# A change to a kernel

A Trainium2 kernel in raw Bass. Each change is traced through the code before it is run; then its result is given, and at the end why.

## The inputs

From the reference program:

~~~python
D_MODEL = 1024
BATCH = 1
SEQ = 512
DEPTH = 1
DEC_BATCH = 8
DEC_SEQ = 1
PAST_LEN = 256
PAGE_SIZE = 128
A_HEADS = 4
A_DQK = 64
A_DV = 2 * A_DQK
A_WIDTH = A_HEADS * A_DV
B_HEADS = 4
B_DH = 64
B_WIDTH = B_HEADS * B_DH
DILATED_GROUPS = ((128, 1), (512, 4), (2048, 16))
N_GROUPS = 3
N_MEM = 256
M_HEADS = 4
M_DH = 64
M_WIDTH = M_HEADS * M_DH
N_BRANCH = 3
Q_BLOCK = 128
RMS_EPS = 1e-6
NEG_INF = -1e30
IN_SPLIT_SIZES = (A_HEADS * 2 * A_DQK, A_HEADS * 2 * A_DQK, A_WIDTH, A_WIDTH,
                  N_GROUPS * 3 * B_WIDTH, B_WIDTH, M_WIDTH, M_WIDTH, N_BRANCH * D_MODEL)
IN_WIDTH = sum(IN_SPLIT_SIZES)
IN_SPLIT_POINTS = tuple(int(v) for v in np.cumsum(IN_SPLIT_SIZES)[:-1])
kernel_name = 'hybrid_diffattn_dilated_memory_decode_step'
~~~

The reference program's inputs, by name, type and shape:

~~~text
x_prompt: float32 [1, 512, 1024]
x_sample: float32 [8, 1, 1024]
mem_prompt: float32 [1, 256, 1024]
cache_diff_kv: float32 [1, 20, 128, 2, 4, 128]
page_table: int32 [8, 2]
cache_win1_kv: float32 [1, 8, 128, 2, 4, 64]
cache_win2_kv: float32 [1, 8, 256, 2, 4, 64]
cache_win3_kv: float32 [1, 8, 256, 2, 4, 64]
cache_mem_kv: float32 [1, 8, 256, 2, 4, 64]
g_norm: float32 [1, 1024]
w_in: float32 [1, 1024, 8192]
g_mem: float32 [1, 1024]
w_mem_kv: float32 [1, 1024, 512]
lambda_q1: float32 [1, 64]
lambda_k1: float32 [1, 64]
lambda_q2: float32 [1, 64]
lambda_k2: float32 [1, 64]
g_subln: float32 [1, 128]
w_proj_a: float32 [1, 512, 1024]
w_proj_b: float32 [1, 256, 1024]
w_proj_m: float32 [1, 256, 1024]
w_out: float32 [1, 1024, 1024]
g_final: float32 [1024]
~~~

## The kernel

This version passes the check below. Parts that the changes do not touch are left out, as marked.

~~~python
from contextlib import ExitStack
import numpy as np
import concourse.bass as bass
from concourse import mybir
D = 1024
T = 512
NS = 8
TT = T + NS
HALF = TT // 2
KT = D // 128
NMEM = 256
CW = 256
# ... lines 13 to 15 left out
QT = T // 128
# ... lines 17 to 32 left out
def build_kernel(nc, ins, outs):
# ... lines 34 to 37 left out
    PARTS = chunk_sequence()
    SEQ = sum(PARTS, [])
    N_A, N_SECOND, N_BM, N_THIRD, N_OUT = (sum(map(len, PARTS[:i])) for i in range(1, 6))
# ... lines 41 to 72 left out
    with ctx:
        def sb(name, shape, dt=f32, where=ctx):
            return where.enter_context(nc.sbuf_tensor(name, shape, dt))
        def sem(name):
            return ctx.enter_context(nc.semaphore(name))
# ... lines 78 to 96 left out
        stage = sb("stage", [128, 2, 512], f32, early)
# ... lines 98 to 125 left out
        narrow = sb("narrow", [128, 2, 512], f32, early)
# ... lines 127 to 151 left out
        sc = {"A": [work[:, 1024 * i:1024 * i + 1024] for i in range(3)] + [prod[:, :]],
              "B": [work[:, 768 * i:768 * i + 768] for i in range(3)]}
        pt = {"A": [work[:, 3072 + 512 * i:3584 + 512 * i] for i in range(2)],
# ... lines 155 to 157 left out
        slim_rows = [narrow, ring[:, 1, :, :]]
# ... lines 159 to 204 left out
        ps = [ctx.enter_context(nc.psum_tensor(f"ps{i}", [128, 1024], f32)) for i in range(2)]
        pt_bank = ctx.enter_context(nc.psum_tensor("pt_bank", [128, 512], f32))
        po_bank = ctx.enter_context(nc.psum_tensor("po_bank", [128, 512], f32))
        bank = [ps[0][:, 0:512], ps[0][:, 512:1024], ps[1][:, 0:512], ps[1][:, 512:1024],
# ... lines 209 to 214 left out
        s_const = sem("const_loaded")
        s_ident = sem("ident_loaded")
        s_gain = [sem(f"gain_loaded{i}") for i in range(2)]
        s_vn = sem("new_values_kept")
        s_ob = sem("o_bm_gated")
        s_biasa = sem("bias_a_loaded")
        s_biasb = sem("bias_b_loaded")
        s_xin = [sem(f"x_loaded{i}") for i in range(7)]
        s_init = sem("init_done")
        s_fold = sem("fold_built")
        s_dv = sem("dve_step")
        s_sq = sem("x_squared")
        s_std = sem("x_std")
        s_xn = sem("x_normed")
        s_xt = sem("x_transposed")
        s_xh = sem("x_hi")
        s_xl = sem("x_lo")
        s_pj = sem("proj_done")
        s_ev = sem("proj_evacuated")
# ... lines 234 to 240 stand in the diff
        s_bm = sem("biased_max")
        s_nm = sem("neg_max")
        s_ex = sem("exps")
        s_cb = sem("probs")
        s_T = sem("probs_transposed")
        s_te = sem("probsT_copied")
        s_pv = sem("pv_done")
        s_oe = sem("o_evacuated")
        s_lexp = sem("lambda_exp")
        s_lsum = sem("lambda_sum")
        s_lam = sem("lambda_and_its_spread")
        s_osq = sem("o_squared")
        s_ov = sem("o_var")
        s_ostd = sem("o_std")
        s_orc = sem("o_rstd")
        s_orh = sem("o_rstd_hi")
        s_orl = sem("o_rstd_lo")
        s_obc = sem("o_rstd_bc")
        s_oa = sem("o_a_done")
# ... lines 260 to 270 left out
        s_sev = sem("samples_probsT_copied")
# ... lines 272 to 308 left out
        def pj_of(u):
            return pj[0] if U0[N_BM] <= u < U0[N_THIRD] else pj[u % 2]
        def sole_bank(u):
            return U0[N_BM] <= u <= U0[N_THIRD]
        U0 = [0]
        for kind, _ in SEQ:
            U0.append(U0[-1] + units_of(kind))
        def ev_of(key):
            return U0[POS[key] + 1]
        JOBS = []
        def job(need, rows, srcs, stores, copies):
            JOBS.append((POS[need], rows, srcs, stores, copies))
        def tok(ap, t):
            return ap[:, 128 * t:128 * t + (128 if t < 4 else NS)]
        for t in range(2):
            job(("mem", 1), 128, [kmT[:, 0, 128 * t:128 * t + 128], kmT[:, 1, 128 * t:128 * t + 128],
# ... lines 325 to 327 left out
        for t in range(5):
            dst = diff_p[128 * t:128 * t + 128, 1, :] if t < 4 else diff_s[:, 1, :]
            job(("in", 5), 128 if t < 4 else NS, [tok(vT[:, h, :], t) for h in range(4)],
                [(dst, 0, 512)], [(v_a[:, t, :], 0, 512)] if t < 4 else [])
        for t in range(5):
            dst = diff_p[128 * t:128 * t + 128, 0, :] if t < 4 else diff_s[:, 0, :]
            job(("in", 3), 128 if t < 4 else NS, [tok(kaT[:, h, :], t) for h in range(4)],
                [(dst, 0, 512)], [])
        J_A = len(JOBS)
        job(("in", 17), NS, [tok(qaT[:, h, :], 4) for h in range(4)], [(q_rows[:, 0:512], 0, 512)], [])
        J_QA = len(JOBS)
        job(("in", 18), NS, [tok(qmT[:, h, :], 4) for h in range(2)], [(q_rows[:, 512:768], 0, 256)], [])
        J_QM = len(JOBS)
        for g in range(3):
            job(("in", 8 + 3 * g), NS, [tok(qbT[:, g, h, :], 4) for h in range(2)],
                [(q_rows[:, 768 + 256 * g:1024 + 256 * g], 0, 256)], [])
        J_QB = len(JOBS)
        J_G = []
        for g in range(3):
            vt = [vT[:, (2 * g) % 4 + h, :] for h in range(2)]
            need = ("in", 9 + 3 * g)
            for t in range(4):
                if g == 0 and t < 3:
                    job(need, 128, [tok(v, t) for v in vt], [], [(v_b[:, 0, t, :], 0, 256)])
                    continue
                if g == 0:
                    srcs = [tok(kbT[:, 0, h, :], t) for h in range(2)] + [tok(v, t) for v in vt]
                    dst = win1_p
                else:
                    srcs = [kbT[:, g, h, 128 * t:128 * t + 128] for h in range(2)] + [v[:, t:T:4] for v in vt]
                    dst = (win2_p, win3_p)[g - 1][t]
                job(need, 128, srcs, [(dst, 0, 512)], [(v_b[:, g, t, :], 256, 512)])
            job(need, NS, [tok(kbT[:, g, h, :], 4) for h in range(2)] + [tok(v, 4) for v in vt],
                [(win_s[g], 0, 512)], [])
# ... lines 362 to 373 stand in the diff
        RINGS = [(k, b) for b in range(4) for k in "AM"]
        for b in range(4):
            RINGS += [("A", 4 + b), ("M", 4 + b), ("B", b)]
        K_AM = len(RINGS) - 1
        RINGS += [("B", b) for b in range(4, NS)]
        NK = len(RINGS)
        VISITS = {3 + 3 * b: b for b in range(NS)}
# ... lines 381 to 387 stand in the diff
                at = (N_SECOND + 1 + k // 2, k % 2)
            elif k < 20:
                at = (N_SECOND + 5 + (k - 8) // 3, (k - 8) % 3)
            else:
                at = (N_BM - 2, k - 20)
            BESIDE.setdefault(at, []).append(("ring", k))
        for h in range(4):
            BESIDE.setdefault((N_SECOND + 3, h), []).append(("rstd", h))
        BESIDE.setdefault((N_BM - 1, 0), []).append(("probs_am", 0))
        BESIDE.setdefault((N_BM - 1, 2), []).append(("rows_b", 0))
        def beside(n, k=None):
            return [e for i in (range(4) if k is None else [k]) for e in BESIDE.get((n, i), [])]
        LOADS = {"A": 2, "M": 1, "B": 3}
        Q_LOADS = {"A": 1, "M": 1, "B": 3}
        KR = []
        cum = [0, 0]
        for k, (kind, _) in enumerate(RINGS):
            cum[k % 2] += 16 * (LOADS[kind] + Q_LOADS[kind])
            KR.append(cum[k % 2])
        OA_UNITS = 4 * QT
# ... lines 408 to 414 stand in the diff
            FILL[which] = {s: (n0 + i // 4, i % 4) for i, s in enumerate(SLOTS[which])}
            SPLIT[which], SPLIT_LO[which] = {}, {}
            if which == "BM":
                SPLIT_LO[which] = {2: [(n0 + 1, 0)], 3: [(n0 + 1, 1)]}
            for s, (n, k) in FILL[which].items():
                if k == 3:
                    for half in range(2):
                        SPLIT[which].setdefault(s + half, []).append((n + 2, half))
                        SPLIT_LO[which].setdefault(min(s + half + 1, LAST_SLOT[which]), []).append((n + 2, half))
        OUT_TILES = [4, 0, 1, 2, 3]
        OUT_ORDER = [(0, t) for t in range(5)] + [(1, t) for t in OUT_TILES]
        out_banks = [pj[0][:, :], pj[1][:, :], bank[0], bank[3]]
        RAWC = [0, 0, 0]
        RAW_AT = []
        for m in range(2 * len(SEQ)):
            RAWC[m % 3] += 32 if (SEQ[m // 2][0] == "proj" and m % 2) else 16
            RAW_AT.append(RAWC[m % 3])
        def unit_part(n, k):
            if SEQ[n][0] == "mem":
                return k, (0, NMEM)
# ... lines 435 to 438 left out
        def _(sp):
            def load_weights(m):
                n, s = divmod(m, 2)
                kind, j = SEQ[n]
                if m >= 3:
                    wait_low(sp, m - 3)
                if kind == "proj" and s == 1:
                    sp.dma_start(w_raw[:, m % 3, 0:2, :], w_pb[:, :, CW * j:CW * j + CW]).then_inc(s_raw[m % 3], 16)
                    sp.dma_start(w_raw[:, m % 3, 2:4, :], w_pm[:, :, CW * j:CW * j + CW]).then_inc(s_raw[m % 3], 16)
                    return
                src = {"mem": w_mem, "in": w_in, "proj": w_pa, "out": w_out}[kind]
                sp.dma_start(w_raw[:, m % 3, :, :],
                             src[:, 4 * s:4 * s + 4, CW * j:CW * j + CW]).then_inc(s_raw[m % 3], 16)
            def load_rows(t):
                src = x_m[128 * (t - 5):128 * (t - 4), :] if t >= 5 else x_s if t == 4 else x_p[128 * t:128 * t + 128, :]
                sp.dma_start(xin[t][0:(NS if t == 4 else 128), :], src).then_inc(s_xin[t], 16)
            load_rows(5)
            sp.dma_start(gm_rows, ins["g_mem"].rearrange("a (k p) -> (a k) p", p=128)).then_inc(s_gain[1], 16)
            sp.dma_start(ident[:, :], ins["c_ident"]).then_inc(s_ident, 16)
            load_rows(6)
            load_weights(0)
            load_weights(1)
            sp.dma_start(g_row, ins["g_norm"]).then_inc(s_gain[0], 16)
            load_rows(0)
            load_rows(1)
            load_weights(2)
            load_rows(2)
            load_rows(3)
            load_rows(4)
            load_weights(3)
            def store_rows(n):
                for J in (i for what, i in beside(n) if what == "job"):
# ... lines 471 to 477 stand in the diff
                load_weights(m)
            for j, t in enumerate(OUT_TILES):
                for c in range(2):
                    sp.wait_ge(s_yo[c], j + 1)
                    cols = slice(512 * c, 512 * c + 512)
                    dst = y_p[128 * t:128 * t + 128, cols] if t < 4 else y_s[:, cols]
                    sp.dma_start(dst, y_nat[0:(128 if t < 4 else NS), t, cols]).then_inc(s_ys, 16)
            sp.wait_ge(s_ys, 160)
        @block.gpsimd
        def _(pool):
            pool.memset(eps[:, :], EPS).then_inc(s_init, 1)
            pool.memset(ssq[:, :], 1.0).then_inc(s_init, 1)
            pool.memset(ones[:, :], 1.0).then_inc(s_init, 1)
            pool.memset(pm_a, 0.0).then_inc(s_init, 1)
            pool.memset(pm_b, 0.0).then_inc(s_init, 1)
            pool.memset(mean_w[:, :], 1.0 / 128).then_inc(s_init, 1)
            for i, n in enumerate(("lambda_q1", "lambda_k1", "lambda_q2", "lambda_k2")):
                pool.dma_start(lam_in[0:1, 64 * i:64 * i + 64], ins[n]).then_inc(s_const, 16)
            pool.dma_start(gs_row, ins["g_subln"]).then_inc(s_const, 16)
            pool.dma_start(pages[:, :], ins["page_table"].rearrange("b n -> (b n)").unsqueeze(0)).then_inc(s_pg, 16)
            def copy_job(J):
                _, rows, _, _, copies = JOBS[J]
                if not copies:
# ... lines 501 to 507 stand in the diff
                    pool.wait_ge(s_km, k - 1)
# ... lines 509 to 515 stand in the diff
                    pool.dma_start(q_all[:, k % 2, 0:256], row[:, 512:768].partition_broadcast(128).rearrange("p a d -> p (a d)")).then_inc(s_kr[k % 2], 16)
                else:
                    pool.dma_start(q_all[:, k % 2, 0:256], row[:, 768:1024].partition_broadcast(128).rearrange("p a d -> p (a d)")).then_inc(s_kr[k % 2], 16)
                    pool.dma_start(q_all[0:64, k % 2, 256:512], row[:, 1024:1280].partition_broadcast(64).rearrange("p a d -> p (a d)")).then_inc(s_kr[k % 2], 16)
                    pool.dma_start(q_all[64:80, k % 2, 256:512], row[:, 1280:1536].partition_broadcast(16).rearrange("p a d -> p (a d)")).then_inc(s_kr[k % 2], 16)
                if kind == "A":
                    for t in range(2):
                        page = pool.value_load(pages[0:1, 2 * b + t:2 * b + t + 1], min_val=0,
                                               max_val=cache_a.shape[0] - 1)
                        pool.dma_start(slot[:, t, :], cache_a[bass.ds(page, 1), :, 0, :].rearrange("a p c -> (a p) c")).then_inc(s_kr[k % 2], 16)
                elif kind == "M":
                    pool.dma_start(slot[:, :, 0:256], cache_m[b, :, :, 0, :]).then_inc(s_kr[k % 2], 16)
                else:
                    pool.dma_start(slot[:, 0, 0:256], cache_1[b, :, 0, :]).then_inc(s_kr[k % 2], 16)
                    pool.dma_start(slot[0:64, 1, 0:256], cache_2[b, :, 0, 0, :]).then_inc(s_kr[k % 2], 16)
                    pool.dma_start(slot[64:80, 1, 0:256], cache_3[b, :, 0, 0, :]).then_inc(s_kr[k % 2], 16)
            def load_values(b):
                if b == 1:
                    pool.wait_ge(s_km, NK)
                elif b > 1:
# ... lines 536 to 545 left out
            def run_beside(n):
                for what, i in beside(n):
                    if what == "job":
                        copy_job(i)
                    elif what == "ring":
                        if i + 2 < NK:
                            load_ring(i + 2)
            for n in range(N_SECOND):
                if n == 3:
                    pool.wait_ge(s_xt, 14)
                    pool.dma_start(bias_a, ins["c_bias_a"]).then_inc(s_biasa, 16)
                run_beside(n)
            pool.wait_ge(s_pg, 16)
            pool.wait_ge(s_xn, 7)
            load_ring(0)
            load_ring(1)
            pool.wait_ge(s_pv, OA_UNITS)
            pool.dma_start(bias_b[:, :, :], ins["c_bias_b"]).then_inc(s_biasb, 16)
            pool.dma_start(bias_sa, ins["c_bias_sa"]).then_inc(s_sbl[0], 16)
            for n in range(N_SECOND, N_BM):
                run_beside(n)
                if n == N_BM - 2:
                    pool.wait_ge(s_nat, J_G[1])
                    pool.wait_ge(s_vn, 10)
# ... lines 570 to 575 stand in the diff
            for i in range(2):
                pool.wait_ge(s_out[i], OUTC[i])
            pool.memset(mixs[:, :, :].bitcast(f32), 0.0).then_inc(s_mz, 1)
            pool.dma_start(g_fin[:, :], ins["g_final"].unsqueeze(0).partition_broadcast(128).rearrange("p a d -> p (a d)")).then_inc(s_gf, 16)
            pool.wait_ge(s_ev, U0[-1])
            for t in range(4):
                pool.dma_start(y_nat[:, t, :], x_p[128 * t:128 * t + 128, :]).then_inc(s_yl, 16)
            pool.dma_start(y_nat[0:NS, 4, :], x_s).then_inc(s_yl, 16)
        XORDER = [5, 6, 0, 1, 2, 3, 4]
        def rows_of(t):
            return NS if t == 4 else 128
        turn = [bank[0], bank[1], bank[4], bank[5]]
        def x_dst(buf_x, buf_m, t, kg):
            if t < 5:
                return buf_x[:, 4 * kg:4 * kg + 4, 128 * t:128 * t + rows_of(t)]
            return buf_m[:, 4 * kg:4 * kg + 4, 128 * (t - 5):128 * (t - 5) + 128]
        def attn_slot(u):
            if u < OA_UNITS:
                return "A", u // QT, u % QT
            u -= OA_UNITS
            if u < OB_UNITS:
                return "B", u // 4, u % 4
            u -= OB_UNITS
            return "M", u // 2, u % 2
        def pairs_through(u):
            v = u - OA_UNITS + 1
            return max(0, v // 2 if v <= OB_UNITS else v - OB_UNITS // 2)
        RANGES = {"A": (0, OA_UNITS), "BM": (OA_UNITS, NU)}
        TURNED = {"A": 3, "BM": 2}
        @block.tensor
        def _(pe):
# ... lines 607 to 621 left out
            def spread_gain():
                pe.wait_ge(s_gain[0], 16)
                for c in range(2):
                    last = pe.matmul(bank[2 + c], ones[0:1, :], g_row[:, 512 * c:512 * c + 512], start=True, stop=True)
# ... lines 626 to 638 left out
            def nat_job(J):
                need, rows, srcs, _, _ = JOBS[J]
                pe.wait_ge(s_ev, U0[need + 1])
                if J >= 2:
                    wait_staged(pe, J - 2)
                for c, src in enumerate(srcs):
                    last = pe.transpose(bank[J % 2][0:rows, 128 * c:128 * c + 128], src, ident[:, :])
                last.then_inc(s_nat, 1)
            def project_unit(n, k):
# ... lines 648 to 652 left out
                u = U0[n] + k
                if u >= 2:
                    pe.wait_ge(s_ev, u if sole_bank(u) else u - 1)
# ... lines 656 to 658 left out
            def project_chunk(n):
                for k in range(units_of(SEQ[n][0])):
                    project_unit(n, k)
                    for what, i in beside(n, k):
                        if what == "job":
# ... lines 664 to 672 left out
            def broadcast_rstd(h):
# ... lines 674 to 678 left out
                dst = (pt_bank, po_bank)[h % 2][:, 0:512]
                own = pick[:, h:h + 1].to_broadcast([128, 128])
                pe.matmul(dst, own, rsq_split[:, 0, :], start=True, stop=False)
                pe.matmul(dst, own, rsq_split[:, 1, :], start=False, stop=True).then_inc(s_obc, 1)
            def scores_pair(u):
# ... lines 684 to 687 left out
                for g in (1, 2):
                    for S, rows in heads:
                        pe.matmul(S[:, 128 + 128 * g:256 + 128 * g], qbT[rows, g, hp, 128 * p:128 * p + 128],
                                  kbT[rows, g, hp, 128 * p:128 * p + 128],
                                  start=True, stop=True)
                for w in range(4):
                    k0 = 128 * max(w - 1, 0)
                    for S, rows in heads:
                        last = pe.matmul(S[32 * w:32 * w + 32, 0:256], qbT[rows, 0, hp, 128 * w + p:128 * w + 128:4],
                                         kbT[rows, 0, hp, k0:k0 + 256], start=True, stop=True)
                        if w == 3:
                            last.then_inc(s_S, 1)
            def scores(u):
# ... lines 701 to 708 left out
                    if attn_slot(u - 2)[0] == "M":
                        pe.wait_ge(s_ex, u - 1)
                if br == "A":
                    if u == 0:
                        pe.wait_ge(s_al, 3)
                    if u == 2 * QT:
                        pe.wait_ge(s_al, 4)
                    for i, (qx, kx) in enumerate(((qah, kah), (qah, kal), (qal, kah))):
                        for c in range(2):
                            rows = slice(64 * c, 64 * c + 64)
                            last = pe.matmul(S[:, 512 * c:512 * c + 128 * (q + 1)],
                                             qx[rows, p, 128 * q:128 * q + 128],
                                             kx[rows, p, 0:128 * (q + 1)], start=(i == 0), stop=(i == 2))
                else:
                    for hh in range(2):
                        rows = slice(64 * hh, 64 * hh + 64)
                        last = pe.matmul(S[:, 512 * hh:512 * hh + 256], qmT[rows, q, 128 * p:128 * p + 128],
                                         kmT[rows, q, :], start=True, stop=True)
                last.then_inc(s_S, 1)
            def transposes(u):
# ... lines 729 to 736 stand in the diff
                last.then_inc(s_T, 1)
            def values_pair(u):
                _, p, q = attn_slot(u)
                hp = q // 2
                pair = (u - OA_UNITS) // 2
# ... lines 742 to 747 stand in the diff
                for i, (g, row, q0, q1) in enumerate(order):
                    for hh in range(2):
                        cols = slice(128 * hp + 64 * hh, 128 * hp + 64 * hh + 64)
                        P = pt["B"][(u - 1 + hh) % 2]
                        out, rhs = po_bank[64 * hh:64 * hh + 64, 256 + q0:256 + q1], P[:, q0:q1]
                        if g:
                            rhs = P[:, 128 + 128 * g:256 + 128 * g]
                        elif row == 0:
                            rhs = P[:, 128:192]
                        elif row < 3:
                            rhs = P[:, q0:q0 + 320].rearrange("p (a c) -> p a c", a=2)[:, :, 0:32]
                            out = out.rearrange("p (a c) -> p a c", a=2)
                        last = pe.matmul(out, v_b[:, g, row, cols], rhs, start=(i == 0), stop=(i == len(order) - 1))
                        if i == len(order) - 1:
                            last.then_inc(s_pv, 1)
            def values(u):
                br, p, q = attn_slot(u)
                if br == "B":
                    if q % 2:
                        values_pair(u)
                    return
                pe.wait_ge(s_te, u + 1)
                P = pt[br][u % 2]
                if br == "A":
                    out = po_bank[:, 128 * q:128 * q + 128]
                    if q == 0 and p > 0:
                        pe.wait_ge(s_oe, p)
                    for k in range(q + 1):
                        last = pe.matmul(out, v_a[:, k, 128 * p:128 * p + 128], P[:, 128 * k:128 * k + 128],
                                         start=(k == 0), stop=(k == q))
                else:
                    pe.wait_ge(s_ob, OB_UNITS // 2 + u - OA_UNITS - OB_UNITS)
                    for k in range(2):
                        for hh in range(2):
                            out = po_bank[64 * hh:64 * hh + 64, 256:384]
                            cols = slice(128 * q + 64 * hh, 128 * q + 64 * hh + 64)
                            last = pe.matmul(out, vm[:, k, cols], P[:, 128 * (2 * hh + k):128 * (2 * hh + k) + 128],
                                             start=(k == 0), stop=(k == 1))
                last.then_inc(s_pv, 1)
            def attention(which):
                a, b = RANGES[which]
                late = TURNED[which]
# ... lines 790 to 798 stand in the diff
                        project_unit(*FILL[which][s - a])
                    if sample_first:
                        sample_values(visit)
                    if a <= s - late - 1:
                        values(s - late - 1)
                    if visit is not None and not sample_first:
                        sample_values(visit)
                    if s - a in FILL[which] and not unit_first:
                        project_unit(*FILL[which][s - a])
                    if a <= s - late < b:
                        transposes(s - late)
            sa = s_a.rearrange("p (t r) -> p t r", t=2)
            smt = s_m.rearrange("p (t r) -> p t r", t=2)
            def samples_rows_am():
                pe.wait_ge(s_kd, K_AM)
                pe.wait_ge(s_new, 2)
                pe.wait_ge(s_oa, 4)
                for t in range(2):
                    pe.transpose(pt_bank[0:64, 128 * t:128 * t + 128], sa[:, t, :], ident[:, :])
                pe.matmul(pt_bank[0:64, 256:257], pm_a, ones[:, 0:1], start=True, stop=True).then_inc(s_sT, 1)
# ... lines 819 to 849 left out
            def sample_values(b):
                wide, slim = wide_rows[b % 2], slim_rows[b % 2]
                pe.wait_ge(s_vr[b % 2], 96 * (b // 2 + 1))
                if b == 0:
                    pe.wait_ge(s_sev, 3)
# ... lines 855 to 885 left out
            transpose_input(1)
            warm_up(6)
            pe.wait_ge(s_xl, 4)
            for i in range(4):
                project_unit(i // 2, i % 2)
                transpose_input(2 + i)
            pe.wait_ge(s_xl, 10)
            project_unit(2, 0)
            transpose_input(6)
            project_unit(2, 1)
            pe.wait_ge(s_xl, 14)
            for k in (2, 3):
                project_unit(2, k)
                for _, i in beside(2, k):
                    nat_job(i)
            pe.wait_ge(s_lam, 1)
            pe.wait_ge(s_const, 16 * 5)
            pe.matmul(bank[3][:, 0:1], ones[0:1, :], lamv[0:1, 6:7], start=True, stop=True)
            pe.matmul(bank[3][:, 1:2], gs_row, ones[0:1, 0:1], start=True, stop=True).then_inc(s_lam, 1)
            for n in range(3, N_A):
# ... lines 906 to 912 stand in the diff
            for n in range(N_SECOND, N_BM):
                if n == N_SECOND + 1:
                    pe.wait_ge(s_init, 6)
                    pe.wait_ge(s_osq, 4)
                    for h in range(4):
                        last = pe.matmul(pt_bank[32 * h:32 * h + 32, 0:512], mean_w[:, :], oraw_sq[h], start=True, stop=True)
                    last.then_inc(s_ov, 1)
                if n == N_BM - 2:
# ... lines 921 to 927 stand in the diff
            pe.wait_ge(s_ex, NU)
            for m in range(4):
                for j in gates_of(m):
                    for k in range(4):
                        project_unit(POS["in", j], k)
                        if m == 0 and k == 0:
                            samples_outputs()
                        if m == 0 and k == 1:
                            pe.wait_ge(s_so, 1)
                            pe.matmul(bank[3][:, 0:32], ones[:, :], sq_s, start=True, stop=True).then_inc(s_saT, 1)
                n = POS["proj", m]
                wait_low(pe, 2 * n + 1)
                for tile in range(2):
                    for hf in range(2):
                        i = 4 * m + 2 * tile + hf
                        a, b = HALF * hf, HALF * hf + HALF
                        if i >= 2:
                            pe.wait_ge(s_mx, i - 1)
                        else:
                            pe.wait_ge(s_ol, 2 + i)
                        for br, kts in enumerate(((0, 1, 2, 3), (4, 5), (6, 7))):
                            last = product(bank[3 * (i % 2) + br][:, 0:HALF],
                                           [(W_SLOT[n], kt, 128 * tile, 128, kt, a, b) for kt in kts], oh, ol)
                        last.then_inc(s_pp, 1)
            pe.wait_ge(s_ev, U0[-1])
# ... lines 953 to 988 left out
        def wait_chunk_used(eng, n):
# ... lines 990 to 992 left out
            else:
                eng.wait_ge(s_pj, U0[n + 1])
        @block.scalar
        def _(act):
            def hi_split(n, halves=(0, 1)):
# ... lines 998 to 1001 left out
                for s in halves:
                    m = 2 * n + s
                    act.wait_ge(s_raw[m % 3], RAW_AT[m])
                    act.activation(high_half(n, s), w_raw[:, m % 3, :, :], ACT.Copy).then_inc(s_hi, 1)
# ... lines 1006 to 1032 left out
            def evacuate_unit(n, k):
                key = SEQ[n]
                kind, j = key
                if N_A <= n < N_SECOND or N_BM <= n < N_THIRD:
                    func = ACT.Copy
# ... lines 1038 to 1041 left out
                else:
                    func = ACT.Copy
                if k == 0:
# ... lines 1045 to 1051 left out
                    if key == ("in", 20):
                        act.wait_ge(s_kd, NK)
                        for i in range(2):
                            act.wait_ge(s_out[i], OUTC[i])
                tile, (a, b) = unit_part(n, k)
                u = U0[n] + k
# ... lines 1058 to 1063 left out
                if kind == "in" and g in (1, 2) and r < 2:
                    j0, j1 = a // 4, min(b, T) // 4
                    row = (qbT, kbT)[r][:, g, tile, :]
                    last = act.activation(row[:, 0:T].rearrange("p (x y) -> p x y", x=4)[:, :, j0:j1],
                                          pj_of(u)[:, 0:4 * (j1 - j0)].rearrange("p (y x) -> p x y", x=4), func)
                    if b > T:
                        last = act.activation(row[:, T:b], pj_of(u)[:, T - a:b - a], func)
                    last.then_inc(s_ev, 1)
                else:
                    act.activation(evac_dest(key, tile, a, b), pj_of(u)[:, 0:b - a], func).then_inc(s_ev, 1)
                if kind == "in" and a and (j in (4, 5) or j in (10, 13, 16)):
                    if j < 6:
                        dst = vn_a[:, 8 * (2 * j - 8 + tile):8 * (2 * j - 8 + tile) + 8]
                    else:
                        g = (j - 10) // 3
                        dst = vn_b[:, 16 * g + 8 * tile:16 * g + 8 * tile + 8]
                    act.wait_ge(s_ev, u + 1)
                    act.activation(dst, evac_dest(key, tile, 512, TT), ACT.Copy).then_inc(s_vn, 1)
            def evacuate(n):
                for k in range(units_of(SEQ[n][0])):
                    evacuate_unit(n, k)
            def stage_job(J):
# ... lines 1086 to 1095 stand in the diff
                        stage_job(i)
            def exps(u):
                br, p, q = attn_slot(u)
                act.wait_ge(s_nm, u + 1)
                k4 = 2 * (u % 4)
                buf = sc[br][u % len(sc[br])]
                if br == "A":
                    kn = 128 * (q + 1)
                    act.activation(buf[:, 0:kn], buf[:, 0:kn], ACT.Exp, bias=nm[:, k4:k4 + 1],
                                   accum_out=sm[:, k4:k4 + 1])
                    act.activation(buf[:, 512:512 + kn], buf[:, 512:512 + kn], ACT.Exp, bias=nm[:, k4 + 1:k4 + 2],
                                   accum_out=sm[:, k4 + 1:k4 + 2]).then_inc(s_ex, 1)
                elif br == "B":
                    act.activation(buf[:, 0:512], buf[:, 0:512], ACT.Exp, bias=nm[:, k4:k4 + 1],
                                   accum_out=sm[:, k4:k4 + 1]).then_inc(s_ex, 1)
                else:
                    for hh in range(2):
                        last = act.activation(buf[:, 256 * hh:256 * hh + 256], ps[u % 2][:, 512 * hh:512 * hh + 256],
                                              ACT.Exp, bias=nm[:, k4 + hh:k4 + hh + 1], scale=SCALE,
                                              accum_out=sm[:, k4 + hh:k4 + hh + 1])
                    last.then_inc(s_ex, 1)
            def copy_probs(u):
# ... lines 1118 to 1122 left out
                w = 128 * (q + 1) if br == "A" else 512
                act.activation(P[:, 0:w], pt_bank[:, 0:w], ACT.Copy).then_inc(s_te, 1)
            def attention(which):
                a, b = RANGES[which]
                turned = TURNED[which]
                for s in range(a, b + turned + 2):
                    v = s - turned - 2
                    if which == "A" and a <= v < b and attn_slot(v)[2] == QT - 1:
                        h = attn_slot(v)[1]
                        act.wait_ge(s_pv, v + 1)
                        act.activation(oraw[:, h, 0:T], po_bank[:, :], ACT.Copy).then_inc(s_oe, 1)
                    fill = FILL[which].get(s - a)
                    late = fill or (which == "BM" and s < a + OB_UNITS)
# ... lines 1136 to 1143 left out
                    for n, half in SPLIT[which].get(s - a, ()):
# ... lines 1145 to 1167 left out
            def high_scaled(m):
                act.wait_ge(s_gm, 2)
                act.wait_ge(s_raw[m % 3], RAW_AT[m])
                for k in range(4):
                    kt = 4 * (m % 2) + k
                    last = act.activation(w_hi[:, m // 2, kt, :], w_raw[:, m % 3, k, :], ACT.Copy, scale=gm[:, kt:kt + 1])
                last.then_inc(s_hi, 1)
            def high_x(i):
                t = XORDER[i]
                for g in (2 * i, 2 * i + 1):
                    act.wait_ge(s_xt, g + 1)
                    src = turn[g % 4].rearrange("p (c t) -> p c t", c=4)[:, :, 0:rows_of(t)]
                    act.activation(x_dst(xh, memh, t, g % 2), src, ACT.Copy).then_inc(s_xh, 1)
            square_root(0)
            act.wait_ge(s_gm, 1)
            act.activation(gm, pj[1][:, 0:8], ACT.Copy).then_inc(s_gm, 1)
# ... lines 1184 to 1210 left out
            act.activation(pick[:, :], pick_in[:, :], ACT.Copy, scale=1.0 / 32).then_inc(s_pick, 1)
            act.activation(lamv[0:1, 2:4], lamv[0:1, 0:2], ACT.Exp).then_inc(s_lexp, 1)
            hi_split(3)
            def high_a(raw, high, pair):
                act.activation(high[:, 2 * pair:2 * pair + 2, :], raw[:, 2 * pair:2 * pair + 2, 0:T],
                               ACT.Copy).then_inc(s_ah, 1)
            for n in range(2, N_A):
# ... lines 1218 to 1221 left out
                if SEQ[n] == ("in", 3):
                    act.wait_ge(s_ev, U0[n + 1])
                    high_a(kaT, kah, 0)
                    high_a(kaT, kah, 1)
                if SEQ[n] in (("in", 0), ("in", 1)):
                    act.wait_ge(s_ev, U0[n + 1])
                    high_a(qaT, qah, SEQ[n][1])
            act.wait_ge(s_nat, J_A)
            attention("A")
# ... lines 1231 to 1233 left out
            for n in range(N_SECOND, N_BM):
                for k in range(4):
                    evacuate_unit(n, k)
                    run_beside(n, k)
                    if n == N_SECOND + 2 and k == 1:
                        act.wait_ge(s_orc, 1)
                        act.activation(rsq_split[:, 0, :], rsq, ACT.Copy).then_inc(s_orh, 1)
                    if n == N_BM - 2 and k == 1:
                        samples_exp_am()
                if n == N_BM - 1:
                    samples_exp_b()
                hi_split(n + 2)
                if n == N_SECOND:
                    act.wait_ge(s_ev, U0[N_SECOND])
# ... lines 1248 to 1251 left out
            attention("BM")
            evacuate_unit(N_THIRD, 0)
            act.wait_ge(s_ob, OB_UNITS // 2 + OM_UNITS)
            act.wait_ge(s_spv, NS)
            for i in range(2):
                act.activation(oh[:, 4 * i:4 * i + 4, 0:T], oz[:, 4 * i:4 * i + 4, 0:T], ACT.Copy).then_inc(s_oh, 1)
# ... lines 1258 to 1261 left out
            act.activation(r_s, bank[3][:, 0:32], ACT.Sqrt, scale=1.0 / 128, bias=eps[:, :]).then_inc(s_sex, 1)
            hi_split(N_THIRD + 2, (0,))
            act.wait_ge(s_so, 2)
            act.activation(oh[:, :, T:TT], oz[:, :, T:TT], ACT.Copy).then_inc(s_oh, 1)
            hi_split(N_THIRD + 2, (1,))
            for m in range(4):
# ... lines 1268 to 1279 left out
                for i in range(4 * m, 4 * m + 4):
                    c, hf = divmod(i, 2)
                    act.wait_ge(s_mix, i + 1)
                    act.activation(mixh[:, c, HALF * hf:HALF * hf + HALF], mix_t[:, i % 2, 0, :], ACT.Copy).then_inc(s_mh, 1)
                if m == 3:
                    act.wait_ge(s_ml, 16)
                    act.wait_ge(s_mz, 1)
                    act.activation(mixs[:, :, 0:NS], mixh[:, :, T:TT], ACT.Copy).then_inc(s_ms, 1)
                    act.activation(mixs[:, :, 32:32 + NS], mixl[:, :, T:TT], ACT.Copy).then_inc(s_ms, 1)
                if m == 3:
                    hi_split(POS["out", 3])
            for i, (c, t) in enumerate(OUT_ORDER):
                r = rows_of(t)
                cols = slice(512 * c, 512 * c + 512)
                if t == 4:
                    act.wait_ge(s_po, i + 1)
                    act.activation(y_cross[:, cols], out_banks[i % 4][32:32 + NS, :], ACT.Copy).then_inc(s_yx, 1)
# ... lines 1297 to 1302 left out
                if c:
# ... lines 1304 to 1309 left out
                    act.activation(y_nat[0:r, t, 0:512], y_nat[0:r, t, 0:512], ACT.Copy,
                                   scale=rstd[0:r, 8 + t:9 + t]).then_inc(s_yo[0], 1)
        @block.vector
        def _(dve):
# ... lines 1314 to 1383 left out
            dve.tensor_copy(lamv[:, 5:6], bank[3][:, 0:1])
            dve.tensor_scalar(gs[:, 1:2], bank[3][:, 1:2], 1.0 - LAM_INIT, None, ALU.mult)
            def sample_scores(k):
# ... lines 1387 to 1392 left out
                if kind == "A":
# ... lines 1394 to 1417 left out
            def biased_max(u):
# ... lines 1419 to 1424 left out
                if br == "A":
# ... lines 1426 to 1446 left out
            def normalise(u):
# ... lines 1448 to 1452 left out
                if br == "A":
# ... lines 1454 to 1464 left out
                    last.then_inc(s_cb, 1)
            def gate_output(u):
                br, p, q = attn_slot(u)
                if br == "A" or (br == "B" and q % 2 == 0):
                    return
                v = u - OA_UNITS
                pair = v // 2 if br == "B" else OB_UNITS // 2 + (v - OB_UNITS)
                dve.wait_ge(s_pv, u + 1)
                z = oz[:, 4 + q // 2, p:T:4] if br == "B" else oz[:, 6 + q, 128 * p:128 * p + 128]
                dve.tensor_tensor(z, po_bank[:, 256:384], z, ALU.mult).then_inc(s_ob, 1)
            def attention(which):
                a, b = RANGES[which]
                for s in range(a, b + TURNED[which] + 1):
                    if a <= s - 3 and (which == "A" or s >= a + OB_UNITS + 3):
                        gate_output(s - 3)
                    if s < b:
                        biased_max(s)
                    if a <= s - 3 and which == "BM" and s < a + OB_UNITS + 3:
                        gate_output(s - 3)
                    if a <= s - 1 < b:
# ... lines 1485 to 1491 stand in the diff
                        own_columns(swork, 0, 0, po_bank[:, 256:288])
                        own_columns(swork, 0, 1, po_bank[:, 384:416], 80).then_inc(s_sev, 1)
                    for n, half in SPLIT_LO[which].get(s - a, ()):
                        lo_split(n, (half,))
            def samples_max(i, e, scores_, bias, rows):
                m1 = smx[0:rows, i:i + 1]
                if bias is None:
                    link(dve.tensor_reduce(m1, scores_, AXX, ALU.max))
                else:
                    link(dve.tensor_tensor_reduce(out=e, in0=scores_, in1=bias, scale=SCALE, scalar=LOWEST,
                                                  op0=ALU.add, op1=ALU.max, accum_out=m1))
                dve.tensor_scalar(snm[0:rows, i:i + 1], m1, -1.0 if bias is not None else -SCALE, None,
                                  ALU.mult).then_inc(s_snm, 1)
            def own_columns(buf, at, t, src, rows=128):
                w = buf[0:rows, at + 256 * t:at + 256 * t + 264]
                return dve.tensor_copy(w.rearrange("p (b x) -> p b x", x=33)[:, :, 0:32:8],
                                       src[0:rows, :].rearrange("p (h b) -> p b h", h=4))
            def samples_norm(i, g):
                dve.wait_ge(s_sex, i + 1)
                link(dve.reciprocal(srs[0:32, i:i + 1], ssm[0:32, i:i + 1]))
                dve.tensor_scalar(g, ident[0:32, 0:32], srs[0:32, i:i + 1], None, ALU.mult).then_inc(s_sG, 1)
            def run_beside(n, k=None):
                for what, i in beside(n, k):
                    if what == "job":
# ... lines 1516 to 1537 left out
            def samples_own_am():
# ... lines 1539 to 1544 left out
                own_columns(region, OWN_M, 1, pt_bank[:, 416:448]).then_inc(s_sev, 1)
                dve.wait_ge(s_ev, U0[N_BM - 1])
# ... lines 1547 to 1558 left out
            for n in range(2, N_A):
# ... lines 1560 to 1566 left out
            dve.wait_ge(s_ev, ev_of(("in", 1)))
# ... lines 1568 to 1576 left out
            attention("A")
            for n in range(N_SECOND, N_BM):
                if n == N_BM - 2:
# ... lines 1580 to 1584 left out
                for k in range(4):
                    run_beside(n, k)
                    if n == N_BM - 2 and k == 2:
# ... lines 1588 to 1592 left out
                if n == N_BM - 1:
# ... lines 1594 to 1596 left out
                if n == N_BM - 3:
# ... lines 1598 to 1603 left out
            attention("BM")
# ... lines 1605 to 1650 left out
            for m in range(4):
# ... lines 1652 to 1654 left out
                dve.wait_ge(s_ev, ev_of(("in", 28 + m)))
                for i in range(4 * m, 4 * m + 4):
# ... lines 1657 to 1663 left out
                    for br in range(3):
                        g = next_gate[:, tile, cols] if (m, br) == (1, 0) else gate[:, br, tile, cols]
                        last = dve.tensor_tensor(mix_t[:, i % 2, br, :], bank[3 * (i % 2) + br][:, 0:HALF], g, ALU.mult)
# ... lines 1667 to 1708 left out
def constants():
# ... lines 1710 to 1721 left out
    rows = np.arange(64)
    ha = (rows // 8) % 4
# ... lines 1724 to 1747 left out
~~~

## The check

Each version is built for the chip and then run in the instruction-level simulator with its race detector on. The run must end, and the outputs must be finite and agree with the reference within bounds. A version can fail by a data race, a semaphore race, a deadlock, NaN or inf, wrong values, a read of memory that it has not written, or a refusal by the build. The simulator fills memory that was never written with NaN and refuses most reads of bytes that still belong to an earlier tile.

## Change 1, to the kernel above

~~~diff
--- before.py
+++ after.py
@@ -234,7 +234,7 @@
         s_nat = sem("nat_done")
         s_stage = sem("nat_staged")
         s_pc = sem("nat_copied")
-        s_out = [sem(f"stage_stored{i}") for i in range(2)]
+        s_out = [sem(f"stage_stored{i}") for i in range(4)]
         s_S = sem("scores")
         s_ah = sem("qk_a_high")
         s_al = sem("qk_a_low")
@@ -362,12 +362,14 @@
             J_G.append(len(JOBS))
         NJ = len(JOBS)
         PC = [0]
-        OUTC = [0, 0]
+        OUTC = [0] * 4
         OUT_AT = []
         for J, (_, _, _, stores, copies) in enumerate(JOBS):
             PC.append(PC[-1] + len(copies))
-            OUTC[J % 2] += 16 * len(stores)
-            OUT_AT.append(OUTC[J % 2])
+            OUTC[J % 4] += 16 * len(stores)
+            OUT_AT.append(OUTC[J % 4])
+        def staged(J, rows, a, b):
+            return (stage, narrow)[J % 4 // 2][0:rows, J % 2, a:b]
         def wait_staged(eng, J):
             eng.wait_ge(s_stage, J + 1)
         V_GUARD = {("in", 5): J_MEM, ("in", 10): J_A, ("in", 13): J_A, ("in", 16): J_G[0]}
@@ -381,7 +383,7 @@
         BESIDE = {}
         seen = [0] * len(SEQ)
         for J, (n, *_) in enumerate(JOBS):
-            BESIDE.setdefault((n + 1, 2 + seen[n] if n == 1 else 4 * seen[n] // 5), []).append(("job", J))
+            BESIDE.setdefault((n + 1, 2 + seen[n] if n == 1 else seen[n] // 2 if n == N_BM - 2 else 4 * seen[n] // 5), []).append(("job", J))
             seen[n] += 1
         for k in range(NK):
             if k < 8:
@@ -408,7 +410,7 @@
         OB_UNITS = 4 * 4
         OM_UNITS = QT * 2
         NU = OA_UNITS + OB_UNITS + OM_UNITS
-        SLOTS = {"A": [0, 1, 2, 4, 6, 8, 10, 12, 14, 16, 17, 18], "BM": [1, 3, 5, 7, 9, 11, 13, 15, 17, 20, 22, 24]}
+        SLOTS = {"A": [0, 1, 2, 4, 6, 8, 10, 12, 16, 17, 18, 19], "BM": [1, 3, 5, 7, 9, 11, 13, 15, 17, 20, 25, 26]}
         LAST_SLOT = {"A": OA_UNITS + 3, "BM": OB_UNITS + OM_UNITS + 2}
         FILL, SPLIT, SPLIT_LO = {}, {}, {}
         for which, n0 in (("A", N_A), ("BM", N_BM)):
@@ -471,7 +473,7 @@
                     _, rows, _, stores, _ = JOBS[J]
                     for dst, a, b in stores:
                         wait_staged(sp, J)
-                        sp.dma_start(dst, stage[0:rows, J % 2, a:b]).then_inc(s_out[J % 2], 16)
+                        sp.dma_start(dst, staged(J, rows, a, b)).then_inc(s_out[J % 4], 16)
             for m in range(4, 2 * len(SEQ)):
                 if m % 2 and m >= 7:
                     store_rows((m - 7) // 2)
@@ -501,7 +503,7 @@
                     return
                 wait_staged(pool, J)
                 for dst, a, b in copies:
-                    pool.tensor_copy(dst, stage[0:rows, J % 2, a:b]).then_inc(s_pc, 1)
+                    pool.tensor_copy(dst, staged(J, rows, a, b)).then_inc(s_pc, 1)
             def load_ring(k):
                 kind, b = RINGS[k]
                 if k >= 2:
@@ -509,7 +511,7 @@
                 slot = ring[:, k % 2, :, :]
                 row = q_rows[b:b + 1, :]
                 for J in range({"A": J_QA, "M": J_QM, "B": J_QM}[kind] - 1, {"A": J_QA, "M": J_QM, "B": J_QB}[kind]):
-                    pool.wait_ge(s_out[J % 2], OUT_AT[J])
+                    pool.wait_ge(s_out[J % 4], OUT_AT[J])
                 if kind == "A":
                     pool.dma_start(q_all[:, k % 2, :], row[:, 0:512].partition_broadcast(128).rearrange("p a d -> p (a d)")).then_inc(s_kr[k % 2], 16)
                 elif kind == "M":
@@ -570,6 +572,9 @@
                     pool.dma_start(bias_sb, ins["c_bias_sb"]).then_inc(s_sbl[1], 16)
             pool.wait_ge(s_nat, NJ)
             pool.memset(own_b, 0.0).then_inc(s_ownb, 1)
+            pool.wait_ge(s_pc, PC[NJ])
+            for i in range(2, 4):
+                pool.wait_ge(s_out[i], OUTC[i])
             for b in range(NS):
                 load_values(b)
             pool.wait_ge(s_so, 2)
@@ -729,8 +734,6 @@
                 br, p, q = attn_slot(u)
                 pe.wait_ge(s_cb, u + 1)
                 pe.wait_ge(s_te, u)
-                if u == OA_UNITS:
-                    pe.wait_ge(s_sev, 3)
                 for k in range(q + 1 if br == "A" else 4):
                     to = (1, 0, 2, 3)[k] if br == "B" else k
                     last = pe.transpose(pt_bank[:, 128 * to:128 * to + 128], sc[br][u % len(sc[br])][:, 128 * k:128 * k + 128], ident[:, :])
@@ -742,6 +745,7 @@
                 pe.wait_ge(s_te, u + 1)
                 if pair == 0:
                     pe.wait_ge(s_pc, PC[NJ])
+                    pe.wait_ge(s_sev, 3)
                 else:
                     pe.wait_ge(s_ob, pair)
                 order = [(1, p, 0, 128), (2, p, 0, 128)] + [(0, w, 32 * w, min(32 * w + 64, 128)) for w in range(4)]
@@ -790,9 +794,9 @@
                 for s in range(a, b + late + 1):
                     if s < b:
                         scores(s)
-                    if which == "BM" and s == a + 1:
+                    if which == "BM" and s == a + 2:
                         samples_probs_b()
-                    unit_first = which == "A" and s - a in FILL[which]
+                    unit_first = s - a in FILL[which] and (which == "A" or s - a > OB_UNITS + OM_UNITS)
                     visit = VISITS.get(s - a) if which == "BM" else None
                     sample_first = visit is not None and s - 3 >= a + OB_UNITS
                     if unit_first:
@@ -906,7 +910,6 @@
                 project_chunk(n)
             wait_staged(pe, J_A - 1)
             pe.wait_ge(s_pc, PC[J_A])
-            pe.wait_ge(s_ev, U0[N_A])
             attention("A")
             pe.wait_ge(s_bm, OA_UNITS)
             pe.wait_ge(s_te, OA_UNITS)
@@ -921,7 +924,7 @@
                     samples_rows_am()
                 project_chunk(n)
             wait_staged(pe, NJ - 1)
-            pe.wait_ge(s_ev, U0[N_BM])
+            pe.wait_ge(s_ev, U0[N_BM - 1])
             pe.wait_ge(s_km, NK)
             attention("BM")
             pe.wait_ge(s_bm, NU)
@@ -1086,10 +1089,10 @@
                 _, rows, srcs, _, _ = JOBS[J]
                 act.wait_ge(s_nat, J + 1)
                 w = 128 * len(srcs)
-                if J >= 2:
-                    act.wait_ge(s_out[J % 2], OUT_AT[J - 2])
-                    act.wait_ge(s_pc, PC[J - 1])
-                act.activation(stage[0:rows, J % 2, 0:w], bank[J % 2][0:rows, 0:w], ACT.Copy).then_inc(s_stage, 1)
+                if J >= 4:
+                    act.wait_ge(s_out[J % 4], OUT_AT[J - 4])
+                    act.wait_ge(s_pc, PC[J - 3])
+                act.activation(staged(J, rows, 0, w), bank[J % 2][0:rows, 0:w], ACT.Copy).then_inc(s_stage, 1)
             def run_beside(n, k):
                 for what, i in beside(n, k):
                     if what == "job":
@@ -1485,7 +1488,7 @@
                         normalise(s - 1)
                     if which == "A" and s == 2:
                         low_a(qaT, qah, qal, 1, 4)
-                    if which == "BM" and s == a + 1:
+                    if which == "BM" and s == a + 2:
                         dve.wait_ge(s_saT, 2)
                         dve.tensor_copy(aT[:, 192:288], po_bank[:, 288:384]).then_inc(s_sev, 1)
                         dve.wait_ge(s_ownb, 1)
~~~

### Trace

1. Hunks in order.
 - `s_out`: four semaphores.
 - `OUTC`/`OUT_AT` are kept mod 4. `staged` picks `stage` or `narrow` by `J % 4 // 2`, half `J % 2`.
 - `BESIDE`: jobs after chunk N_BM-2 sit at `seen // 2`.
 - `SLOTS`: A ends 16,17,18,19; BM ends 20,25,26.
 - SP store, Pool copy and q-row waits follow `staged` and mod 4.
 - Pool waits `s_pc` PC[NJ] and `s_out[2..3]` before `load_values`.
 - PE: `s_sev` 3 moves from `transposes` to `values_pair`; `samples_probs_b` moves to slot 2; `unit_first` also holds for BM slots above 24; `s_ev` U0[N_A] is removed and U0[N_BM] becomes U0[N_BM-1].
 - ACT: the stage guard looks back four jobs.
 - DVE: the sample block moves to slot 2.

2. Staging slots by hand. J=0: `stage` half 0; J=1: `stage` half 1; J=2: `narrow` half 0; J=3: `narrow` half 1; J=4: `stage` half 0 again. ACT before J=4 waits `s_out[0] >= OUT_AT[0]` and `s_pc >= PC[1]`, which is the copies of job 0. For general J, PC[J-3] counts jobs 0..J-4, which include the previous holders of the slot. PSUM stays two-deep: `bank[J % 2]`, guarded by `wait_staged(pe, J - 2)`. The copies are SBUF to SBUF and legal on Pool.

3. Could two stores on one `s_out` be in flight, so that a wait is met by a mixture? Job J+4 is staged only after OUT_AT[J] is reached, and its store waits for staging. A job without a store (g=0, t<3) leaves the cumulative value unchanged, so its successor still waits for the earlier real store. The Trainium skill warns (DMA page) that in-flight DMAs sharing a semaphore can mix their counts; here they are serialised by that ACT wait.

4. q-row reads: Pool waits `s_out[J % 4] >= OUT_AT[J]`. For B, J runs over J_QM-1..J_QB-1, four consecutive jobs and so four different semaphores, each at its own value. The DRAM rows have landed before they are read.

5. Does `narrow` collide with its later owner? `slim_rows[0]` is `narrow`, filled by `load_values(0)`. Pool now first waits `s_pc` PC[NJ] and both `s_out[2]`, `s_out[3]` at OUTC. That covers the last copies and the last stores. The end-of-phase waits on `range(2)` still cover `stage`, and Pool has by then waited on 2 and 3. ACT at ("in", 20) waits only 0 and 1. That chunk's destination lies in left-out lines, but branch gates written while `sample_values` is still reading `narrow` could not have lived there in the passing version, if the chunk is a BM fill. Whether something else holds `narrow` when job 2 stages is in the left-out declarations and is not guessed.

6. Can that Pool wait deadlock? The last jobs sit beside N_BM-1. SP stores them at m = 2(N_BM-1)+7 = 2N_BM+5, before that m's own load. The load before it, m = 2N_BM+4, waits for low part 2N_BM+1, chunk N_BM half 1. SPLIT_LO puts only chunk N_BM+1 in slots 2 and 3, so chunk N_BM's low parts precede BM attention. Pool therefore advances, and PE's `s_vr` wait at slot 3 can be met.

7. Moved jobs: five jobs, positions 0,0,1,1,2 instead of 0,0,1,2,3. The fifth needs the store of the first in the same chunk. The old version already waited at k=1 for the first job's store (its J-2), so SP reaches `store_rows(N_BM-1)` by then. At k=2 the job was appended before `rows_b`. PE and ACT both take their order from `BESIDE`.

8. Slots A. PE and DVE run s = 0..19, ACT 0..20. i=11 is slot 19: hi halves at 19 and 20, both low halves at min(..,19) = 19. DVE at slot 19 waits for ACT slot 20, where ACT first waits `s_pv` 16 for the head copy. PE gives that in slot 19 by `values(15)`, which needs `s_te` 16 from ACT and not DVE's low split. No cycle appears.

9. Slots BM. PE and DVE run 0..26, ACT 0..27. i=11 is slot 26: hi at 26 and 27, low both at 26. PE slot 25 projects first, then `values(22)` and `transposes(23)`. Slot 26 waits for the evacuation of slot 25's unit, while ACT needs at most `transposes(23)`, issued already. DVE's `gate_output(23)` in slot 26 needs `values(23)`, which depends only on ACT and earlier gates. Raw loads 2N_BM+8 and +9 wait for low parts 2N_BM+5 and +6, split by slot 16. This closes.

10. Removed `s_ev` U0[N_A]. Score operands are guarded by `s_al` 3 and then 4, values by PC[J_A]; scores use `ps`. The fill units wait on `s_ev` u-1 for `pj`. Nothing printed depends on the removed wait.

11. `s_ev` U0[N_BM-1]. Is chunk N_BM-1 a score operand? Group 2's jobs sit beside it, their `need` is N_BM-2, and they read `kbT`; `qbT` and `qmT` jobs come earlier in the list. All B and M operands are thus evacuated. A gate in that chunk would be read by DVE after `s_pv`, which follows `s_te`, which ACT raises after its own evacuations. For `pj[1]`, slot 1's unit is U0[N_BM], a `sole_bank` unit waiting `s_ev >= U0[N_BM]`; sample work starts at slot 2, behind it on PE.

12. `s_sev` 3 move. `transposes(OA_UNITS)` at slot 2 now writes `pt_bank` without it. Who still reads `pt_bank`? DVE's `own_columns(... pt_bank[:, 416:448])` precedes attention on DVE, and PE waits `s_cb` 17, raised by a later DVE normalise. The moved DVE block reads only `po_bank` 256:416. Its next printed PE writer is `values_pair`, first issued in slot 4 (u = OA_UNITS+1), which waits `s_sev` 3; `sample_values(0)` in slot 3 waits too. `samples_probs_b` also precedes the transposes, so its own waits (left out) cover ACT's earlier sample exps.

13. Does the block deadlock? DVE slot 2 does `biased_max(a+2)`, whose scores PE issued before `samples_probs_b`, then waits `s_saT` 2, which PE raises in its own slot 2. `s_ownb` comes from Pool ahead of the new waits. It closes.

14. Weighing: no printed fault. The riskiest new access is ACT's staging into `narrow`. Its later owner is closed by `pool.wait_ge(s_out[i], OUTC[i])` for i = 2, 3; its earlier owners stay unseen. Next comes the transpose without `s_sev`, closed by `s_cb` and PE order. The forecast is a pass, with residual risk in the left-out lines.

Verdict before the run: it passes the check (chance of passing: 80 in 100).

### Result

The version passed the check. It also gave the right result on a Trainium2 chip.

## Why change 1 passed

A near version failed with a data race:

~~~text
RaceCondition: Single-core race (core 0)
WRITE(narrow) without proper synchronization with prior op READ(narrow) which is Pool instruction #126, but this WRITE is only synchronized with Pool instructions through #123. The current op is SDMA packets on SWDGE queue 0 (qPoolDynamic) engines 0,1,2,3,4,5,6,7,8,9,10,11,12,13,14,15 (#101 on engine 0).
Prior Instruction I-735 :  PL TensorCopy wait:S[nat_staged]>=31 out=[dt.float32@v_b_set+2816:[[3072, 128], [1, 256]]] in=[dt.float32@narrow_set+256:[[1024, 128], [1, 256]]]  update:S[nat_copied]++1
[cut]
~~~

From that version to this one:

~~~diff
--- before.py
+++ after.py
@@ -573,4 +573,5 @@
             pool.wait_ge(s_nat, NJ)
             pool.memset(own_b, 0.0).then_inc(s_ownb, 1)
+            pool.wait_ge(s_pc, PC[NJ])
             for i in range(2, 4):
                 pool.wait_ge(s_out[i], OUTC[i])
~~~

The change lends `narrow` to jobs whose `J % 4` is 2 or 3, although `load_values(0)` later fills the same buffer as `slim_rows[0]`. `narrow` therefore has two kinds of reader to outlast: the SP stores, counted by `s_out[2]` and `s_out[3]`, and the Pool copies, counted by `s_pc`.

The near version waited only for the stores. Its message names a Pool TensorCopy with `wait:S[nat_staged]>=31`, which is job 30. 30 % 4 = 2, so the source is `narrow` half 0, columns 256 to 511. Its destination offset 2816 = 2·1024 + 3·256 is `v_b[:, 2, 3, :]`. The later access is a write of `narrow` by SDMA packets on the Pool queue (likely the first `load_values`). That write was ordered only behind Pool instruction #123, while the copy is #126.

`pool.wait_ge(s_pc, PC[NJ])` adds the missing order, because the last increment comes from that copy. The deciding rule is that standing earlier on Pool's queue does not show the copy has finished. It comes from the message, and agrees with the Trainium skill's GPSIMD page: completion gates what waits on the semaphore and does not hold back the next Pool instruction. In the kernel before the change `narrow` was no staging buffer. Damage on a chip from the near version: not run.

The trace in hindsight. The forecast was right. Step 5 decided it: it named `slim_rows[0]` as the later owner and gave both waits, `s_pc` for the copies and `s_out` for the stores.

Step 14 is false where it says "Its later owner is closed by `pool.wait_ge(s_out[i], OUTC[i])`". The near version had that line and raced; the copy of job 30 needs `pool.wait_ge(s_pc, PC[NJ])`.

The pass settles, for the simulator, the doubts about earlier owners of `narrow`, the hidden waits of `samples_probs_b` and the deadlock questions of steps 6, 8, 9 and 13. Steps 5, 11 and 12 rested partly on left-out lines, step 5 with a guess about the gates of ("in", 20). The chip run gave the right result.

To carry over. When a buffer is lent to a second use before a DMA refills it, list every reader of the loan and find a completion wait for each (a DMA read earlier in the refill's own ring needs none), including a copy issued earlier on the same Pool queue as the DMA, for which an explicit drain on Pool serves too; waiting for the stores does not cover the copies.
